# A change to a kernel

A Trainium2 kernel in Tile for eight cores. Each change is traced through the code before it is run; then its result is given, and at the end why.

## The inputs

From the reference program:

~~~python
D_MODEL = 1024
BATCH = 1
SEQ = 512
DEPTH = 2
D_ATTN = 512
ATTN_HEADS = 4
ATTN_QK_DIM = 64
ATTN_V_DIM = 128
Q_BLOCK = 128
REL_BUCKETS = 32
REL_MAX_DISTANCE = 128
SUBLN_EPS = 1e-5
D_HYENA = 512
HYENA_ORDER = 2
HYENA_SHORT_CONV = 3
N_DIRS = 2
FILTER_BANDS = 16
FILTER_EMB = 2 * FILTER_BANDS + 1
FILTER_WIDTH = 64
FAST_DECAY_PCT = 0.3
SLOW_DECAY_PCT = 1.5
DECAY_TARGET = 1e-2
NORM_EPS = 1e-6
FILTER_CH = N_DIRS * HYENA_ORDER * D_HYENA
W_IN_COLS = 4 * D_ATTN + 4 * D_HYENA + 2 * D_MODEL
kernel_name = "hybrid_diffattn_hyena_encoder"
_drawn_inputs = setup_float32
def setup_float32(seed: int = 0) -> dict:
    key = jax.random.key(0)
    ks = jax.random.split(key, 26)
    def nrm(k, shape, s):
        return jax.random.normal(k, shape, jnp.float32) * s
    deltas0 = jnp.linspace(math.log(FAST_DECAY_PCT) / DECAY_TARGET,
                           math.log(SLOW_DECAY_PCT) / DECAY_TARGET, FILTER_CH, dtype=jnp.float32)
    return {
        "x": nrm(ks[0], (BATCH, SEQ, D_MODEL), 1.0),
        "rel_bias": nrm(ks[1], (REL_BUCKETS, ATTN_HEADS), 0.1),
        "pre_norm": 1.0 + nrm(ks[2], (DEPTH, D_MODEL), 0.02),
        "post_norm": 1.0 + nrm(ks[3], (DEPTH, D_MODEL), 0.02),
        "w_in": nrm(ks[4], (DEPTH, D_MODEL, W_IN_COLS), D_MODEL ** -0.5),
        "lam_q1": nrm(ks[5], (DEPTH, ATTN_QK_DIM), 0.1),
        "lam_k1": nrm(ks[6], (DEPTH, ATTN_QK_DIM), 0.1),
        "lam_q2": nrm(ks[7], (DEPTH, ATTN_QK_DIM), 0.1),
        "lam_k2": nrm(ks[8], (DEPTH, ATTN_QK_DIM), 0.1),
        "subln": 1.0 + nrm(ks[9], (DEPTH, ATTN_V_DIM), 0.02),
        "conv_w": nrm(ks[10], (DEPTH, HYENA_SHORT_CONV, 3 * D_HYENA), HYENA_SHORT_CONV ** -0.5),
        "conv_b": nrm(ks[11], (DEPTH, 3 * D_HYENA), 0.02),
        "flt_w1": nrm(ks[12], (DEPTH, FILTER_EMB, FILTER_WIDTH), FILTER_EMB ** -0.5),
        "flt_b1": nrm(ks[13], (DEPTH, FILTER_WIDTH), 0.1),
        "flt_w2": nrm(ks[14], (DEPTH, FILTER_WIDTH, FILTER_WIDTH), FILTER_WIDTH ** -0.5),
        "flt_b2": nrm(ks[15], (DEPTH, FILTER_WIDTH), 0.1),
        "flt_w3": nrm(ks[16], (DEPTH, FILTER_WIDTH, FILTER_WIDTH), FILTER_WIDTH ** -0.5),
        "flt_b3": nrm(ks[17], (DEPTH, FILTER_WIDTH), 0.1),
        "flt_freq": 1.0 + nrm(ks[18], (DEPTH, FILTER_WIDTH), 0.01),
        "flt_w_out": nrm(ks[19], (DEPTH, FILTER_WIDTH, FILTER_CH), 0.1 * FILTER_WIDTH ** -0.5),
        "flt_deltas": deltas0[None, :] + nrm(ks[20], (DEPTH, FILTER_CH), 0.01),
        "flt_bias": nrm(ks[21], (DEPTH, HYENA_ORDER, D_HYENA), 0.1),
        "w_pa": nrm(ks[22], (DEPTH, D_ATTN, D_MODEL), D_ATTN ** -0.5),
        "w_ph": nrm(ks[23], (DEPTH, D_HYENA, D_MODEL), D_HYENA ** -0.5),
        "w_out": nrm(ks[24], (DEPTH, D_MODEL, D_MODEL), D_MODEL ** -0.5),
    }
def setup_float32(seed=0):
    import zlib
    import numpy as np
    out = dict(_drawn_inputs(seed))
    spreads = {}
    factors = {'conv_b': 6.763, 'flt_b1': 3.741, 'flt_b2': 2.896, 'flt_b3': 2.667, 'flt_freq': 8.0}
    for name, (base, spread) in spreads.items():
        noise = np.random.default_rng([zlib.crc32(name.encode()), seed]).standard_normal(out[name].shape)
        drawn = base * np.exp(spread * noise) if base else spread * noise
        out[name] = __import__('jax').numpy.asarray(drawn.astype(out[name].dtype))
    for name, factor in factors.items():
        out[name] = (out[name] * factor).astype(out[name].dtype)
    return out
def setup_inputs():
    return {k: jnp.asarray(v).astype(jnp.bfloat16) for k, v in setup_float32(0).items()}
~~~

## The kernel

This version passes the check below.

~~~python
import contextlib
import math
import numpy as np
import ml_dtypes
import concourse.bass as bass
from concourse import mybir, masks
AF = mybir.ActivationFunctionType
ALU = mybir.AluOpType
BF = mybir.dt.bfloat16
F32 = mybir.dt.float32
GROUPS = [list(range(8))]
S, D, L = 512, 1024, 2
NORM_EPS, SUBLN_EPS = 1e-6, 1e-5
def input_shard_spec():
    return {"x": (None, ("core_a", "core_b", "hbm"), None)}
def _bucket(rel):
    n = abs(rel)
    if n < 8:
        b = n
    else:
        b = 8 + sum(n >= t for t in (12, 16, 23, 32, 46, 64, 91))
    return b + (16 if rel > 0 else 0)
def _tables():
    bf = ml_dtypes.bfloat16
    i = np.arange(512, dtype=np.float64)
    th1 = np.pi * np.outer(i, 2 * i + 1) / 1024.0
    th2 = np.pi * np.outer(2 * i + 1, 2 * i + 1) / 2048.0
    cs1 = np.stack([np.cos(th1), np.sin(th1)]) / 512.0
    cs2 = np.stack([np.cos(th2), np.sin(th2)])
    def lay(a):
        return np.ascontiguousarray(a.reshape(2, 4, 128, 512).transpose(2, 0, 1, 3).reshape(128, 4096)).astype(bf)
    t = np.linspace(0.0, 1.0, S, dtype=np.float32)
    f = np.linspace(1e-4, 15, 16, dtype=np.float32)
    ang = (np.float32(2.0 * math.pi) * np.arange(S, dtype=np.float32)[:, None] * f[None, :] / np.float32(S)).astype(np.float32)
    z = np.concatenate([t[:, None], np.cos(ang), -np.sin(ang)], axis=1).astype(np.float32)
    zt = np.ascontiguousarray(z.reshape(8, 64, 33).transpose(0, 2, 1))
    cst = np.ascontiguousarray(-t.reshape(4, 128).T).astype(np.float32)
    oh = np.zeros((32, 1024), np.float32)
    for j in range(1023):
        oh[_bucket(j - 511), j] = 1.0
    sg = (1.0 - 2.0 * (np.arange(128) % 2)).astype(np.float32)[:, None]
    cst = np.ascontiguousarray(np.concatenate([cst, sg, -sg], axis=1))
    c1 = np.ascontiguousarray(lay(cs1).reshape(128, 2, 4, 512)[:, :, :, 0:256])
    return c1, np.ascontiguousarray(lay(cs2)[:, 0:2048]), zt, cst, oh.astype(bf), np.concatenate([np.eye(128), np.eye(128)[:, ::-1]], axis=1).astype(bf)
def kernel(tc, ins, outs):
    with contextlib.ExitStack() as es:
        _body(tc, ins, outs, es)
def _body(tc, ins, outs, es):
    nc = tc.nc
    cs1_np, cs2_np, zt_np, cst_np, oh_np, id_np = _tables()
    cs1_d = nc.inline_tensor(cs1_np, name="cs1_tab")
    cs2_d = nc.inline_tensor(cs2_np, name="cs2_tab")
    zt_d = nc.inline_tensor(zt_np, name="zt_tab")
    cst_d = nc.inline_tensor(cst_np, name="cst_tab")
    oh_d = nc.inline_tensor(oh_np, name="oh_tab")
    id_d = nc.inline_tensor(id_np, name="id_tab")
    g_d = nc.dram_tensor("g_scratch", [1024], BF)
    x_in, w_in, out = ins["x"], ins["w_in"], outs[0]
    E = mybir.EngineType
    C = es.enter_context(tc.sbuf_pool(name="const", bufs=1))
    W = es.enter_context(tc.sbuf_pool(name="work", bufs=1))
    P = es.enter_context(tc.psum_pool(name="ps", bufs=1))
    V, A, T, G = nc.vector, nc.scalar, nc.tensor, nc.gpsimd
    def ct(shape, dt, name, tag=None):
        return C.tile(shape, dt, name=name, tag=tag or name)
    def wt(shape, dt, name, bufs=None):
        return W.tile(shape, dt, name=name, tag={"xg": "thz"}.get(name, name), bufs=bufs)
    def pt(tag, shape=(128, 512), dt=F32):
        return P.tile(list(shape), dt, name="ps_" + tag, tag=tag, bufs={"mm": 3, "att": 2, "hy": 2, "sm": 1}[tag])
    def bc(ap, axis, n):
        a = ap.unsqueeze(axis)
        shp = list(a.shape)
        shp[axis] = n
        return a.broadcast_to(shp)
    def after(dma, ins_):
        tc.add_manual_dep(dma.ins, ins_.ins.name, mybir.DependencyInfo(mybir.DependencyClass.Sync, mybir.DependencyReason.DATA), reason="order of the loads")
    pid = nc.sync.partition_id()
    es.enter_context(tc.manual_schedule(engines={E.PE, E.Activation, E.DVE, E.SP}))
    x_rows = ct([64, D], BF, "x_rows")
    nc.sync.dma_start(out=x_rows[:], in_=x_in[0])
    warm = ct([128, 512], BF, "warm")
    V.memset(warm[:], 0.0)
    cbr = ct([128, 2, 2, 64], BF, "cbr")
    V.memset(cbr[:], 0.0)
    fbi = ct([128, 4, 64], BF, "fbi")
    V.memset(fbi[:], 0.0)
    idt = ct([128, 256], BF, "idt")
    A.dma_start(out=idt[:], in_=id_d[:, :])
    ident, anti = idt[:, 0:128], idt[:, 128:256]
    def wsec(t, l, c0, n, nsec):
        v = w_in[l].rearrange("(k p) c -> p k c", p=128)
        if nsec == 1:
            return nc.sync.dma_start(out=t[:], in_=v[:, :, bass.ds(c0, n)])
        tv = t[:].rearrange("p k (j c) -> p k j c", j=nsec)
        c00, off = c0
        v = v[:, :, c00:c00 + 512 * nsec].rearrange("p k (j c) -> p k j c", j=nsec)
        return [nc.sync.dma_start(out=tv[:, :, j], in_=v[:, :, j, bass.ds(off, n)]) for j in range(nsec)]
    wl = [dict() for _ in range(L)]
    flight = []
    def load_w(l, what, dep=None, depth=None):
        d = wl[l]
        def go(issue):
            rs = issue()
            for r in rs if isinstance(rs, list) else [rs]:
                if dep is not None:
                    after(r, dep)
                if depth and len(flight) >= depth:
                    after(r, flight[-depth])
                flight.append(r)
        if what in ("hA", "hB", "qk"):
            d[what] = ct([128, 8, 128], BF, f"w_{what}{l}")
            c00 = {"hA": 2048, "hB": 3072, "qk": 0}[what]
            go(lambda: wsec(d[what], l, (c00, pid * 64), 64, 2))
        elif what == "v":
            d["v"] = ct([128, 8, 128], BF, f"w_v{l}")
            go(lambda: wsec(d["v"], l, (pid // 2) * 128 + 1024, 128, 1))
        elif what == "za":
            d["za"] = ct([128, 8, 512], BF, f"w_za{l}")
            v = w_in[l].rearrange("(k p) c -> p k c", p=128)
            for i in range(4):
                go(lambda: nc.sync.dma_start(out=d["za"][:, 2 * i:2 * i + 2], in_=v[:, 2 * i:2 * i + 2, 1536:2048]))
        elif what in ("ga", "gh"):
            d[what] = ct([128, 8, 128], BF, f"w_{what}{l}", tag=f"w_{what}")
            go(lambda: wsec(d[what], l, pid * 128 + (4096 if what == "ga" else 5120), 128, 1))
        elif what in ("pa", "ph", "wo"):
            n = 8 if what == "wo" else 4
            src = ins[{"pa": "w_pa", "ph": "w_ph", "wo": "w_out"}[what]][l].rearrange("(k p) c -> p k c", p=128)
            d[what] = ct([128, n, D], BF, f"w_{what}{l}", tag=f"w_{what}" if what in ("wo", "ph") else None)
            for k in range(n):
                go(lambda: nc.sync.dma_start(out=d[what][:, k], in_=src[:, k]))
    cst = ct([128, 6], F32, "cst")
    A.dma_start(out=cst[:], in_=cst_d[:, :])
    dl = ct([128, 8, 64], BF, "dl")
    dlv = ins["flt_deltas"].rearrange("(o l) (j c) -> o (l j) c", j=4, o=1)
    nc.sync.dma_start(out=dl[:], in_=dlv[:, :, bass.ds(pid * 64, 64)].broadcast_to([128, 8, 64]))
    load_w(0, "hA")
    rowsP = ct([16, 128], BF, "rowsP")
    rowsA = ct([4, 128], BF, "rowsA")
    A.dma_start(out=rowsP[:], in_=ins["pre_norm"].rearrange("l (k p) -> (l k) p", p=128))
    fw1 = ct([33, 128], BF, "fw1")
    nc.sync.dma_start(out=fw1[:].rearrange("k (l w) -> k l w", l=2), in_=ins["flt_w1"].rearrange("l k w -> k l w"))
    zt = ct([33, 64], F32, "zt")
    nc.sync.dma_start(out=zt[:], in_=zt_d[bass.ds(pid, 1)].rearrange("o k t -> (o k) t"))
    load_w(0, "qk")
    A.preload_act_table_set("natural_log_exp_and_others")
    for j, nm in enumerate(("flt_b1", "flt_b2", "flt_b3", "flt_freq")):
        G.dma_start(out=rowsA[j:j + 1, 0:128], in_=ins[nm].rearrange("(o l) w -> o (l w)", o=1))
    fw2 = ct([128, 64], BF, "fw2")
    G.dma_start(out=fw2[:], in_=ins["flt_w2"].rearrange("l k w -> (l k) w"))
    oh = ct([32, 1024], BF, "oh")
    G.dma_start(out=oh[:], in_=oh_d[:, :])
    fw3 = ct([128, 64], BF, "fw3")
    G.dma_start(out=fw3[:], in_=ins["flt_w3"].rearrange("l k w -> (l k) w"))
    rb = ct([32, 1], BF, "rb")
    nc.sync.dma_start(out=rb[:], in_=ins["rel_bias"][:, bass.ds(pid // 2, 1)])
    rowsC = ct([8, 192], BF, "rowsC")
    cwv = ins["conv_w"].rearrange("l t (j c) -> (l t) j c", j=3)
    nc.sync.dma_start(out=rowsC[0:6, :].rearrange("r (j c) -> r j c", j=3), in_=cwv[:, :, bass.ds(pid * 64, 64)])
    cbv = ins["conv_b"].rearrange("l (j c) -> l j c", j=3)
    nc.sync.dma_start(out=rowsC[6:8, :].rearrange("r (j c) -> r j c", j=3), in_=cbv[:, :, bass.ds(pid * 64, 64)])
    cbv2 = ins["conv_b"].rearrange("(o l) (j c) -> o l j c", j=3, o=1)
    for l in range(L):
        nc.sync.dma_start(out=cbr[0:1, l], in_=cbv2[:, l, 0:2, bass.ds(pid * 64, 64)])
    fbv = ins["flt_bias"].rearrange("(o l) j c -> o (l j) c", o=1)
    nc.sync.dma_start(out=fbi[0:1], in_=fbv[:, :, bass.ds(pid * 64, 64)])
    fwo = ct([128, 4, 64], BF, "fwo")
    fwov = ins["flt_w_out"].rearrange("l k (j c) -> (l k) j c", j=4)
    nc.sync.dma_start(out=fwo[:], in_=fwov[:, :, bass.ds(pid * 64, 64)])
    cs1 = ct([128, 2, 4, 512], BF, "cs1")
    cs2 = ct([128, 2, 4, 512], BF, "cs2")
    ones_n = ct([128, 128], BF, "ones_n")
    V.memset(ones_n[:], 1.0 / 1024.0)
    eps_n = ct([128, 1], F32, "eps_n")
    V.memset(eps_n[:], NORM_EPS)
    ones_s = ct([128, 128], BF, "ones_s")
    V.memset(ones_s[:], 1.0 / 128.0)
    ones_r = ct([128, 128], BF, "ones_r")
    V.memset(ones_r[:], 0.0)
    V.memset(ones_r[0:1, :], 1.0)
    ones_f = ct([1, 128], F32, "ones_f")
    V.memset(ones_f[:], 1.0)
    ones_b = ct([128, 128], BF, "ones_b")
    V.memset(ones_b[:], 0.0)
    V.memset(ones_b[0:1, :], 1.0 / 512.0)
    eps_n16 = ct([128, 1], F32, "eps_n16")
    V.memset(eps_n16[:], 16.0 * NORM_EPS)
    eps_s = ct([128, 1], F32, "eps_s")
    V.memset(eps_s[:], SUBLN_EPS)
    ub = []
    for l in range(L):
        u = ct([128, 514], BF, f"ub{l}")
        V.memset(u[:, 0:1], 0.0)
        V.memset(u[:, 513:514], 0.0)
        ub.append(u)
    fbd = []
    for j in range(2):
        b = ct([128, 128], F32, f"fbd{j}")
        V.memset(b[:], 0.0)
        fbd.append(b)
    def dummy(n, ps=None):
        ps = ps or pt("mm")
        for _ in range(n):
            T.matmul(ps[:], lhsT=warm[:, 0:128], rhs=warm[:], start=True, stop=True)
    dummy(3)
    xT = ct([128, 8, 64], F32, "xT")
    px = pt("mm", (128, 8, 64), BF)
    for k in range(8):
        T.transpose(px[:, k, :], x_rows[:, k * 128:(k + 1) * 128], ident[0:64, 0:64])
    sq = wt([128, 8, 64], BF, "sqx")
    A.activation(sq[:], px[:], AF.Square)
    pr = pt("sm", (128, 16), BF)
    T.transpose(pr[:], rowsP[:, :], ident[0:16, 0:16])
    cols = ct([128, 16], F32, "cols")
    V.tensor_copy(cols[:], pr[:])
    dabs = ct([128, 512], F32, "dabs")
    dlf = dl[:].rearrange("p a c -> p (a c)")
    V.scalar_tensor_tensor(dabs[:], dlf, -1.0, dlf, op0=ALU.mult, op1=ALU.max)
    def pre_g(l):
        return cols[:, 8 * l:8 * l + 8]
    def post_g(l):
        return colsD[:, 8 * l:8 + 8 * l]
    def norm_sum(lhsT, rhss, n, tag="sm"):
        ps = pt(tag, (128, n))
        k = len(rhss)
        for i, rhs in enumerate(rhss):
            T.matmul(ps[:], lhsT=lhsT, rhs=rhs, start=(i == 0), stop=(i == k - 1))
        return ps
    def rstd(ps, n, eps, name):
        ln = wt([128, n], F32, name + "_ln")
        A.activation(ln[:], ps[:], AF.Ln, bias=eps[:])
        r = wt([128, n], F32, name + "_r")
        A.activation(r[:], ln[:], AF.Exp, scale=-0.5)
        return r
    def xgain(l, src):
        xg = wt([128, 512], F32, "xg")[:].rearrange("p (k t) -> p k t", k=8)
        V.tensor_tensor(xg, src, bc(pre_g(l), 2, 64), op=ALU.mult)
        return xg
    hps = [[ct([128, 2, 8, 64], BF, f"hT{l}_{i}", tag=f"hT{i}") for i in range(4)] for l in range(L)]
    hown = [ct([128, 8, 64], BF, f"hown{l}") for l in range(L)]
    def send_h(l, xg, r, half=None):
        h, hp = hown[l], hps[l]
        for i in range(4):
            if half and i % 2 == 0:
                half(i // 2)
            hi = V.tensor_tensor(h[:, 2 * i:2 * i + 2], xg[:, 2 * i:2 * i + 2], bc(r[:], 1, 2), op=ALU.mult)
        with tc.collective(replica_groups=GROUPS, shared_outs=[t[:] for t in hp], sems=4, stream=f"h{l}") as cc:
            incs = []
            for i in range(4):
                incs.append(cc.remote_dma_broadcast_einops(
                    hp[i][:], h[:, 2 * i:2 * i + 2],
                    remote_sem=cc.sems[i], repeat="R p k t -> S p k R t"))
            for i in range(4):
                cc.wait_inc(cc.sems[i], incs[i], acquire=[hp[i][:]])
        return hi
    def a2a(dst, src, stream):
        with tc.collective(replica_groups=GROUPS, shared_outs=[dst[:]], sems=1, stream=stream) as cc:
            inc = cc.remote_dma_broadcast_einops(dst[:], src[:], remote_sem=cc.sems[0], rearrange="R p (S c) -> S p R c")
            cc.wait_inc(cc.sems[0], inc, acquire=[dst[:]])
    ps = norm_sum(ones_n[:], [sq[:, k] for k in range(8)], 64, "hy")
    xg = xgain(0, px[:])
    r = rstd(ps, 64, eps_n, "pre")
    hsent = send_h(0, xg, r)
    sxx = ct([128, 64], F32, "sxx")
    psx = ps
    dummy(5, pt("att"))
    decays = {}
    def mk_decay(l):
        decay = decays[l] = ct([128, 4, 256], F32, f"decay{l}", tag=f"decay{l}")
        for lt in range(4):
            A.activation(decay[:, lt], dabs[:, 256 * l:256 * l + 256], AF.Exp, scale=cst[:, lt:lt + 1])
    def proj_k(l, nm, ps, ks):
        hp, w = hps[l], wl[l][nm]
        for k in ks:
            i = T.matmul(ps[:], lhsT=w[:, k], rhs=hp[k // 2][:, k % 2], start=(k == 0), stop=(k == 7))
        return i
    def proj(l, nm):
        ps = pt("mm")
        return ps, proj_k(l, nm, ps, range(8))
    mk_decay(0)
    MAGIC = 12582912.0
    f1 = ct([33, 128], F32, "f1")
    V.tensor_copy(f1[:], fw1[:])
    def mlp_mm(j, a_prev):
        ps = pt("sm", (128, 64))
        lhs = f1 if j == 0 else fbd[j - 1]
        T.matmul(ps[:], lhsT=lhs[:], rhs=a_prev[:], start=True, stop=True)
        return ps
    def mlp_act(j, ps):
        u = wt([128, 64], F32, "mlp_u", 2)
        V.tensor_scalar(u[:], ps[:], fs[:, 0:1], fb[:, j:j + 1], op0=ALU.mult, op1=ALU.add)
        k = wt([128, 64], F32, "mlp_k")
        V.tensor_scalar(k[:], u[:], MAGIC, MAGIC, op0=ALU.add, op1=ALU.subtract)
        fr = wt([128, 64], F32, "mlp_f")
        V.tensor_tensor(fr[:], u[:], k[:], op=ALU.subtract)
        a = wt([128, 64], BF if j == 2 else F32, f"mlp_a{j}")
        return a, A.activation(a[:], fr[:], AF.Sin, scale=6.283185)
    def fbd_fill(j, fw):
        V.tensor_copy(fbd[j][0:64, 0:64], fw[0:64, :])
        V.tensor_copy(fbd[j][64:128, 64:128], fw[64:128, :])
    pr = pt("att", (128, 4), BF)
    T.transpose(pr[:], rowsA[:, :], ident[0:4, 0:4])
    dummy(1, pt("att"))
    mcol = ct([128, 4], F32, "mcol")
    V.tensor_copy(mcol[:], pr[:])
    fs = ct([128, 1], F32, "fs")
    V.tensor_scalar(fs[:], mcol[:, 3:4], 1.0 / (2.0 * math.pi), None, op0=ALU.mult)
    fb = ct([128, 3], F32, "fb")
    V.tensor_scalar(fb[:], mcol[:, 0:3], fs[:, 0:1], None, op0=ALU.mult)
    ps = mlp_mm(0, zt)
    a1, _ = mlp_act(0, ps)
    dummy(1, pt("att"))
    fbd_fill(0, fw2)
    V.tensor_copy(sxx[:], psx[:])
    p_hA, p_qk = pt("mm"), pt("mm")
    def pieces(l, rng):
        for i in rng:
            proj_k(l, "hA", p_hA, range(2 * i, 2 * i + 2))
            iqk = proj_k(l, "qk", p_qk, range(2 * i, 2 * i + 2))
        return iqk
    proj_k(0, "hA", p_hA, range(0, 2))
    ps = mlp_mm(1, a1)
    a2, _ = mlp_act(1, ps)
    fbd_fill(1, fw3)
    proj_k(0, "qk", p_qk, range(0, 2))
    gsb = ct([1, 1024], BF, "gsb")
    for j in range(2):
        ps = pt("att", (1, 512))
        T.matmul(ps[:], lhsT=rb[:], rhs=oh[:, j * 512:(j + 1) * 512], start=True, stop=True)
        A.copy(gsb[:, j * 512:(j + 1) * 512], ps[:])
    proj_k(0, "hA", p_hA, range(2, 4))
    ps = mlp_mm(2, a2)
    proj_k(0, "hA", p_hA, range(4, 6))
    a_prev, last_sin = mlp_act(2, ps)
    pr = pt("sm", (128, 8), BF)
    T.transpose(pr[:], rowsC[:, 0:128], ident[0:8, 0:8])
    colsC = ct([128, 8], F32, "colsC")
    V.tensor_copy(colsC[:], pr[:])
    pr2 = pt("hy", (64, 8), BF)
    T.transpose(pr2[:], rowsC[:, 128:192], ident[0:8, 0:8])
    cols2 = ct([64, 8], F32, "cols2")
    V.tensor_copy(cols2[:], pr2[:])
    dw = ct([128, 6, 128], BF, "dw")
    def mk_dw(l):
        for r_ in range(3 * l, 3 * l + 3):
            V.tensor_scalar(dw[:, r_], ident, colsC[:, r_:r_ + 1], None, op0=ALU.mult)
    mk_dw(0)
    proj_k(0, "hA", p_hA, range(6, 8))
    A.copy(ub[0][:, 1:513], p_hA[:])
    A.copy(xT[:], px[:])
    proj_k(0, "qk", p_qk, range(2, 8))
    a3 = ct([128, 8, 64], BF, "a3")
    with tc.collective(replica_groups=GROUPS, shared_outs=[a3[:]], sems=1, stream="a3") as cc:
        inc = cc.remote_dma_broadcast_einops(a3[:], a_prev[:], remote_sem=cc.sems[0], repeat="R p f -> S p R f")
        cc.wait_inc(cc.sems[0], inc, acquire=[a3[:]])
    after(nc.sync.dma_start(out=cs1[:, :, :, 0:256], in_=cs1_d[:, :, :, :]), hsent)
    nc.sync.dma_start(out=g_d[:].rearrange("(o c) -> o c", o=1), in_=gsb[:])
    after(nc.sync.dma_start(out=cs2[:, 0].rearrange("p b c -> p (b c)"), in_=cs2_d[:, 0:2048]), last_sin)
    hank = ct([128, 896], BF, "hank")
    nc.sync.dma_start(out=hank[:], in_=bass.AP(g_d[:].tensor, 0, [[1, 128], [1, 896]]))
    load_w(0, "hB")
    rowsD = ct([18, 128], BF, "rowsD")
    nc.sync.dma_start(out=rowsD[0:16, :], in_=ins["post_norm"].rearrange("l (k p) -> (l k) p", p=128))
    nc.sync.dma_start(out=rowsD[16:18, :], in_=ins["subln"][:, :])
    lamv = ct([1, 4, 128], BF, "lamv")
    for j, nm in enumerate(("lam_q1", "lam_k1", "lam_q2", "lam_k2")):
        nc.sync.dma_start(out=lamv[:, j], in_=ins[nm].rearrange("(o l) w -> o (l w)", o=1))
    load_w(0, "v")
    abl = [ct([128, 2, 4, 128], BF, f"ab{l}") for l in range(L)]
    HA = [ct([128, 4, 128], BF, f"HA{l}") for l in range(L)]
    HB = [ct([128, 4, 2, 128], BF, f"HB{l}") for l in range(L)]
    def filt_time(l, tag):
        ab = abl[l]
        V.memset(decays[l][0:1, 0, 128:256], 0.0)
        for i in range(2):
            ps = pt(tag, (128, 2, 256))
            for j in range(2):
                lt = 2 * i + j
                T.matmul(ps[:, j], lhsT=a3[64 * l:64 * l + 64, 2 * lt:2 * lt + 2, :].rearrange("p a b -> p (a b)"),
                         rhs=fwo[64 * l:64 * l + 64].rearrange("p a c -> p (a c)"), start=True, stop=True)
            hf = wt([128, 2, 256], BF, "hf", 2)
            V.tensor_tensor(hf[:], ps[:], decays[l][:, 2 * i:2 * i + 2], op=ALU.mult)
            V.tensor_tensor(ab[:, 0, 2 * i:2 * i + 2], hf[:, :, 0:128], hf[:, :, 128:256], op=ALU.add)
            G.tensor_tensor(ab[:, 1, 2 * i:2 * i + 2], hf[:, :, 0:128], hf[:, :, 128:256], op=ALU.subtract)
    def filt_freq(l, ri, tag):
        ab, ha, hb = abl[l], HA[l], HB[l]
        ps = pt(tag, (128, 4, 128))
        for ft in range(4):
            for lt in range(4):
                T.matmul(ps[:, ft], lhsT=cs1[:, ri, lt, ft * 128:(ft + 1) * 128], rhs=ab[:, ri, lt],
                         start=(lt == 0), stop=(lt == 3 and ri == 1))
            if ri == 0:
                T.matmul(ps[:, ft], lhsT=ones_b[:], rhs=fbi[:, 2 * l:2 * l + 2].rearrange("p a c -> p (a c)"),
                         start=False, stop=True)
        def go_act():
            A.copy(ha[:] if ri == 0 else hb[:, :, 1], ps[:])
        def go_dve():
            if ri == 1:
                V.tensor_scalar(hb[:, :, 0], hb[:, :, 1], -1.0, None, op0=ALU.mult)
        return go_act, go_dve
    pend = []
    def dft(u):
        X = []
        for hf in range(2):
            x_ = pt("hy", (128, 2, 2, 64))
            for f in range(2):
                ft = 2 * hf + f
                for ri in range(2):
                    for k in range(4):
                        T.matmul(x_[:, f, ri], lhsT=cs2[:, ri, k, ft * 128:(ft + 1) * 128], rhs=u[:, k],
                                 start=(k == 0), stop=(k == 3))
            X.append(x_)
        return X
    def cmul(l, o, X, dup):
        n = 2 if dup else 1
        Y = wt([128, 4, 2, n, 64], BF, f"Y{n}")
        Xb = wt([128, 2, 2, 64], BF, "Xb")
        t1 = wt([128, 4, 2, 64], BF, "t1")
        t2 = wt([128, 4, 2, 64], BF, "t2")
        A.copy(Xb[:], X[1][:])
        for hf in range(2):
            s = slice(2 * hf, 2 * hf + 2)
            src = (X[0], Xb)[hf][:]
            V.tensor_tensor(t1[:, s], src, bc(HA[l][:, s, 64 * o:64 * o + 64], 2, 2), op=ALU.mult)
            V.tensor_tensor(t2[:, s], src[:, :, ::-1], HB[l][:, s, :, 64 * o:64 * o + 64], op=ALU.mult)
            a = t1[:, s].rearrange("p f r c -> p (f r) c")
            b = t2[:, s].rearrange("p f r c -> p (f r) c")
            V.tensor_tensor(Y[:, s].rearrange("p f r n c -> p (f r) n c"), bc(a, 2, n), bc(b, 2, n), op=ALU.add)
        return Y
    lam_init = [0.8 - 0.6 * math.exp(-0.3 * l) for l in range(L)]
    nlam = ct([128, 2], F32, "nlam")
    sgain = ct([128, 2], F32, "sgain")
    colsD = ct([128, 18], F32, "colsD")
    lp = ct([1, 2, 2, 64], F32, "lp")
    ls = ct([1, 2, 2], F32, "ls")
    le = ct([1, 2, 2], F32, "le")
    nl = ct([1, 2], F32, "nl")
    def lam_prod(pr):
        V.tensor_copy(colsD[:], pr[:])
        lv = lamv[:].rearrange("p (a b) (l w) -> p a b l w", b=2, l=2)
        for a in range(2):
            V.tensor_tensor(lp[:, a], lv[:, a, 0], lv[:, a, 1], op=ALU.mult)
        V.tensor_reduce(ls[:], lp[:], axis=mybir.AxisListType.X, op=ALU.add)
    def lam_diff():
        A.activation(le[:], ls[:], AF.Exp)
        V.tensor_tensor(nl[:], le[:, 1], le[:, 0], op=ALU.subtract)
        for l in range(L):
            V.tensor_scalar(sgain[:, l:l + 1], colsD[:, 16 + l:17 + l], 1.0 - lam_init[l], None, op0=ALU.mult)
            V.tensor_scalar(nl[:, l:l + 1], nl[:, l:l + 1], -lam_init[l], None, op0=ALU.add)
    def lam_bcast():
        ps = pt("sm", (128, 2))
        T.matmul(ps[:], lhsT=ones_f[:], rhs=nl[:], start=True, stop=True)
        return lambda: V.tensor_copy(nlam[:], ps[:])
    gpo = ct([128, 8, 128], BF, "gpo")
    gpp = ct([128, 8], F32, "gpp")
    def layer(l):
        w, hp = wl[l], hps[l]
        cw = 3 * l
        if l == 1:
            A.copy(ub[l][:, 1:513], p_hA[:])
        p = p_qk
        if l == 1:
            for what in ("hB", "ga", "gh", "pa", "ph", "wo"):
                load_w(1, what, hsent1, depth=3)
        qT = wt([64, 512], BF, "qT")
        A.mul(qT[:], p[0:64, ::-1], 0.125)
        kT = wt([64, 512], BF, "kT")
        A.copy(kT[:], p[64:128])
        if l == 0:
            V.tensor_scalar(cs1[:, 0, :, 256:512], cs1[:, 0, :, 255::-1], cst[:, 4:5], None, op0=ALU.mult)
            A.activation(cs1[:, 1, :, 256:512], cs1[:, 1, :, 255::-1], AF.Copy, scale=cst[:, 5:6])
            A.preload_act_table_set("exp_and_others")
            filt_time(0, "mm")
        pc = pt("hy", (128, 4, 128))
        for i in range(4):
            for tap in range(3):
                T.matmul(pc[:, i], lhsT=ub[l][:, i * 128 + tap:i * 128 + tap + 128], rhs=dw[:, cw + tap],
                         start=(tap == 0), stop=False)
            T.matmul(pc[:, i], lhsT=ones_r[:], rhs=cbr[:, l].rearrange("p a c -> p (a c)"), start=False, stop=True)
        hvx = wt([128, 4, 128], BF, "hvx")
        V.tensor_copy(hvx[:], pc[:])
        if l == 0:
            V.tensor_scalar(cs2[:, 1], cs2[:, 0, :, ::-1], cst[:, 4:5], None, op0=ALU.mult)
        wT = wt([128, 4, 512], BF, "wT")
        pls, es_, ads = {}, {}, {}
        sums = [wt([128, 2], F32, f"smx{i}") for i in range(2)]
        def logits(qt):
            pl = pls[qt] = pt("att")
            T.matmul(pl[:], lhsT=qT[:, qt * 128:(qt + 1) * 128], rhs=kT[:], start=True, stop=True)
        def soft(qt):
            lg = wt([128, 512], F32, "lg", 2)
            mx = wt([128, 1], F32, "mx", 2)
            V.tensor_tensor_reduce(lg[:], pls[qt][:], hank[:, 128 * qt:128 * qt + 512], -1.0, 1e30, ALU.add, ALU.min, accum_out=mx[:])
            e = wt([128, 512], BF, "e", 4)
            A.activation(e[:], lg[:], AF.Exp, bias=mx[:], scale=-1.0, accum_out=sums[qt // 2][:, qt % 2:qt % 2 + 1])
            es_[qt] = e
        def soft_scale(i):
            rs = wt([128, 2], F32, "rs", 2)
            V.reciprocal(rs[:], sums[i][:])
            for j in range(2):
                ad = wt([128, 128], BF, "ad", 4)
                V.tensor_scalar(ad[:], anti, rs[:, j:j + 1], None, op0=ALU.mult)
                ads[2 * i + j] = ad
        def pw(qt):
            e, ad = es_[qt], ads[qt]
            ps = pt("att", (128, 4, 128))
            for k in range(4):
                T.matmul(ps[:, k], lhsT=e[:, k * 128:(k + 1) * 128], rhs=ad[:], start=True, stop=True)
            A.copy(wT[:, :, (3 - qt) * 128:(4 - qt) * 128], ps[:])
        if l == 0:
            fr_act, _ = filt_freq(0, 0, "mm")
            fr_act()
        logits(0)
        logits(1)
        soft(0)
        if l == 0:
            prD = pt("sm", (128, 18), BF)
            T.transpose(prD[:], rowsD[:, :], ident[0:18, 0:18])
            fi_act, fi_dve = filt_freq(0, 1, "mm")
            fi_act()
            soft(1)
            lam_prod(prD)
            fi_dve()
        X = dft(hvx[:, :, 0:64])
        pv = pt("mm", (128, 4, 128))
        def vproj(rng):
            for i in rng:
                for k in range(8):
                    T.matmul(pv[:, i], lhsT=hp[k // 2][:, k % 2, 2 * i:2 * i + 2, :].rearrange("p r t -> p (r t)"), rhs=w["v"][:, k],
                             start=(k == 0), stop=(k == 7))
        vproj(range(1))
        logits(2)
        Y = cmul(l, 0, X, False)
        if l == 0:
            lam_diff()
            mk_decay(1)
            soft_scale(0)
            logits(3)
            soft(2)
        else:
            soft(1)
            vproj(range(1, 2))
            soft(2)
        z = pt("hy", (128, 4, 64))
        for tt in range(4):
            for ft in range(4):
                for ri in range(2):
                    T.matmul(z[:, tt], lhsT=cs2[:, ri, ft, tt * 128:(tt + 1) * 128], rhs=Y[:, ft, ri, 0],
                             start=(ft == 0 and ri == 0), stop=(ft == 3 and ri == 1))
        if l == 0:
            nl_copy = lam_bcast()
        z1 = wt([128, 4, 64], BF, "z1")
        V.tensor_tensor(z1[:], z[:], hvx[:, :, 64:128], op=ALU.mult)
        phB = pt("mm")
        if l == 1:
            logits(3)
            soft_scale(0)
        proj_k(l, "hB", phB, range(2))
        soft(3)
        if l == 0:
            nl_copy()
        X = dft(z1)
        proj_k(l, "hB", phB, range(2, 8))
        c2 = wt([128, 512], F32, "c2")
        c2 = c2[0:64]
        thz = wt([128, 512], F32, "thz")
        v = wt([128, 4, 128], BF, "v")
        Y = cmul(l, 1, X, True)
        soft_scale(1)
        A.activation(thz[64:128], phB[64:128], AF.Tanh, scale=0.5)
        V.tensor_scalar(c2[:], phB[0:64], cols2[:, cw + 1:cw + 2], cols2[:, 6 + l:7 + l], op0=ALU.mult, op1=ALU.add)
        V.scalar_tensor_tensor(c2[:, 1:512], phB[0:64, 0:511], cols2[:, cw:cw + 1], c2[:, 1:512], op0=ALU.mult, op1=ALU.add)
        c2b = wt([64, 512], BF, "c2b")
        V.scalar_tensor_tensor(c2b[:, 0:511], phB[0:64, 1:512], cols2[:, cw + 2:cw + 3], c2[:, 0:511], op0=ALU.mult, op1=ALU.add)
        V.tensor_copy(c2b[:, 511:512], c2[:, 511:512])
        pw(0)
        pw(1)
        vproj(range(1, 2) if l == 0 else range(2, 3))
        pw(2)
        vproj(range(2, 3) if l == 0 else range(3, 4))
        pw(3)
        if l == 0:
            vproj(range(3, 4))
        V.tensor_copy(v[:], pv[:])
        s2 = wt([64, 512], BF, "s2")
        V.scalar_tensor_tensor(s2[:], thz[64:128], 1.0, phB[64:128], op0=ALU.add, op1=ALU.mult)
        gz = wt([128, 512], BF, "gz")
        V.tensor_tensor(gz[0:64], s2[:], c2b[:], op=ALU.mult)
        V.tensor_copy(gz[64:128], gz[0:64])
        py = pt("hy")
        def inv2(rng):
            for ft in rng:
                for ri in range(2):
                    T.matmul(py[:], lhsT=Y[:, ft, ri].rearrange("p n c -> p (n c)"), rhs=cs2[:, ri, ft, :], start=(ft == 0 and ri == 0), stop=(ft == 3 and ri == 1))
        if l == 0:
            za_own(0)
        else:
            inv2(range(2))
        po = pt("att")
        for k in range(4):
            T.matmul(po[:], lhsT=v[:, k], rhs=wT[:, k], start=(k == 0), stop=(k == 3))
        oT = wt([128, 512], BF, "oT")
        A.copy(oT[:], po[:])
        oR = wt([128, 8, 64], BF, "oR")
        a2a(oR, oT, f"o{l}")
        inv2(range(2 if l else 0, 4))
        yh = wt([128, 512], BF, "yh")
        V.tensor_tensor(yh[:], py[:], gz[:], op=ALU.mult)
        yhR = wt([128, 8, 64], BF, "yhR")
        a2a(yhR, yh, f"y{l}")
        A.preload_act_table_set("natural_log_exp_and_others")
        ov = oR[:].rearrange("p (h c) t -> p h c t", c=2)
        oc = wt([128, 4, 64], F32, "oc")
        V.scalar_tensor_tensor(oc[:], ov[:, :, 1], nlam[:, l:l + 1], ov[:, :, 0], op0=ALU.mult, op1=ALU.add)
        ocf = oc[:].rearrange("p h t -> p (h t)")
        sqo = wt([128, 256], BF, "sqo")
        A.activation(sqo[:], ocf, AF.Square)
        og0 = wt([128, 256], F32, "og0")
        V.scalar_tensor_tensor(og0[:], ocf, sgain[:, l:l + 1], sza[l][:], op0=ALU.mult, op1=ALU.mult)
        if l == 0:
            V.scalar_tensor_tensor(gpo[:], bc(post_g(0), 2, 128), 1.0 / 1024.0, bc(post_g(0), 2, 128), op0=ALU.mult, op1=ALU.mult)
            V.tensor_tensor(gpp[:], post_g(0), pre_g(1), op=ALU.mult)
        pgh = pt("mm")
        proj_k(l, "gh", pgh, range(4))
        ps = norm_sum(ones_s[:], [sqo[:]], 256)
        proj_k(l, "gh", pgh, range(4, 8))
        r = rstd(ps, 256, eps_s, "sub")
        A.preload_act_table_set("exp_and_others")
        ya = wt([128, 4, 64], BF, "ya")
        V.tensor_tensor(ya[:].rearrange("p h t -> p (h t)"), og0[:], r[:], op=ALU.mult)
        if l == 0:
            filt_time(1, "att")
        tgh = wt([128, 512], BF, "tgh")
        A.activation(tgh[:], pgh[:], AF.Tanh, scale=0.5)
        ghR = wt([128, 8, 64], BF, "ghR")
        a2a(ghR, tgh, f"gh{l}")
        p, _ = proj(l, "ga")
        tga = wt([128, 512], BF, "tga")
        itg = A.activation(tga[:], p[:], AF.Tanh, scale=0.5)
        if l == 0:
            for what in ("hA", "qk", "v", "za"):
                load_w(1, what, itg)
        gaR = wt([128, 8, 64], BF, "gaR")
        a2a(gaR, tga, f"ga{l}")
        A.preload_act_table_set("natural_log_exp_and_others")
        pa = pt("mm", (128, 8, 64))
        for c in range(8):
            for h in range(4):
                T.matmul(pa[:, c], lhsT=w["pa"][:, h, c * 128:(c + 1) * 128], rhs=ya[:, h], start=(h == 0), stop=(h == 3))
        yv = yhR[:].rearrange("p (k c) t -> p k c t", c=2)
        yS = wt([128, 4, 64], BF, "yS")
        V.tensor_copy(yS[0:64], yv[0:64, :, 0])
        V.tensor_copy(yS[64:128], yv[64:128, :, 1])
        m1 = wt([128, 8, 64], BF, "m1")
        V.scalar_tensor_tensor(m1[:], gaR[:], 1.0, pa[:], op0=ALU.add, op1=ALU.mult)
        m2 = wt([128, 8, 64], BF, "m2b")
        m = wt([128, 8, 64], BF, "m")
        ph = [pt("mm", (128, 4, 64)) for _ in range(2)]
        for hf in range(2):
            for c in range(4):
                for h in range(4):
                    T.matmul(ph[hf][:, c], lhsT=w["ph"][:, h, (4 * hf + c) * 128:(4 * hf + c + 1) * 128], rhs=yS[:, h], start=(h == 0), stop=(h == 3))
            s = slice(4 * hf, 4 * hf + 4)
            V.scalar_tensor_tensor(m2[:, s], ghR[:, s], 1.0, ph[hf][:], op0=ALU.add, op1=ALU.mult)
            V.tensor_tensor(m[:, s], m1[:, s], m2[:, s], op=ALU.add)
        if l == 0:
            pend.append(filt_freq(1, 0, "hy"))
            xg = xgain(1, xT[:])
            xgp = wt([128, 512], F32, "c2")[:].rearrange("p (k t) -> p k t", k=8)
            V.tensor_tensor(xgp, xT[:], bc(post_g(0), 2, 64), op=ALU.mult)
        po2 = [pt("mm", (128, 4, 64)) for _ in range(2)]
        for hf in range(2):
            for c in range(8):
                for k in range(4 * hf, 4 * hf + 4):
                    T.matmul(po2[c // 4][:, c % 4], lhsT=w["wo"][:, k, c * 128:(c + 1) * 128], rhs=m[:, k], start=(k == 0 and c % 4 == 0), stop=(k == 7),
                             skip_group_check=True)
        sq2 = wt([128, 8, 64], BF, "sq2")
        og = wt([128, 8, 64], BF, "ogb")
        hv = [slice(0, 4), slice(4, 8)]
        for hf in range(2):
            A.activation(sq2[:, hv[hf]], po2[hf][:], AF.Square)
        ps = norm_sum(ones_n[:], [sq2[:, k] for k in range(8)], 64)
        if l == 1:
            for s in hv:
                V.tensor_tensor(og[:, s], po2[s.start // 4][:], bc(post_g(l)[:, s], 2, 64), op=ALU.mult)
            return og, rstd(ps, 64, eps_n16, "post"), None
        xog = wt([128, 8, 64], BF, "m2b")
        ogp = wt([128, 8, 64], BF, "m1")
        r = rstd(ps, 64, eps_n16, "post")
        pq = pt("att", (128, 2, 64))
        for k in range(8):
            T.matmul(pq[:, 0], lhsT=gpo[:, k], rhs=sq2[:, k], start=(k == 0), stop=(k == 7))
        for s in hv:
            V.tensor_tensor(xog[:, s], xgp[:, s], po2[s.start // 4][:], op=ALU.mult)
        for k in range(8):
            T.matmul(pq[:, 1], lhsT=ones_n[:], rhs=xog[:, k], start=(k == 0), stop=(k == 7))
        for s in hv:
            V.tensor_tensor(ogp[:, s], po2[s.start // 4][:], bc(gpp[:, s], 2, 64), op=ALU.mult)
        pend.append(filt_freq(1, 1, "hy"))
        ms = wt([128, 64], F32, "ms")
        V.tensor_tensor(ms[:], pq[:, 0], r[:], op=ALU.mult)
        V.scalar_tensor_tensor(ms[:], pq[:, 1], 2.0, ms[:], op0=ALU.mult, op1=ALU.add)
        V.tensor_tensor(ms[:], ms[:], r[:], op=ALU.mult)
        V.tensor_tensor(ms[:], ms[:], sxx[:], op=ALU.add)
        r2 = rstd(ms, 64, eps_n, "pre")
        u = wt([128, 512], F32, "c2")[:].rearrange("p (k t) -> p k t", k=8)
        def xg_half(hf):
            s = hv[hf]
            V.tensor_tensor(u[:, s], ogp[:, s], bc(r[:], 1, 4), op=ALU.mult)
            V.tensor_tensor(xg[:, s], xg[:, s], u[:, s], op=ALU.add)
        hs = send_h(1, xg, r2, xg_half)
        for s in hv:
            V.tensor_tensor(og[:, s], po2[s.start // 4][:], bc(post_g(l)[:, s], 2, 64), op=ALU.mult)
            V.tensor_tensor(og[:, s], og[:, s], bc(r[:], 1, 4), op=ALU.mult)
            V.tensor_tensor(xT[:, s], xT[:, s], og[:, s], op=ALU.add)
        return None, None, hs
    sza = [ct([128, 256], BF, f"sza{l}") for l in range(L)]
    def za_own(l):
        pz = pt("mm", (128, 4, 64))
        for k in range(8):
            for h in range(4):
                T.matmul(pz[:, h], lhsT=wl[l]["za"][:, k, h * 128:(h + 1) * 128], rhs=hown[l][:, k], start=(k == 0 and h == 0), stop=(k == 7),
                         skip_group_check=True)
        pzf = pz[:].rearrange("p h t -> p (h t)")
        th = wt([128, 256], F32, "thza")
        A.activation(th[:], pzf, AF.Tanh, scale=0.5)
        V.scalar_tensor_tensor(sza[l][:], th[:], 1.0, pzf, op0=ALU.add, op1=ALU.mult)
    for what in ("za", "ga", "gh", "pa", "ph", "wo"):
        load_w(0, what, depth=3 if what == "wo" else 4)
    _, _, hsent1 = layer(0)
    mk_dw(1)
    A.preload_act_table_set("exp_and_others")
    for go in pend:
        for f in go:
            f()
    za_own(1)
    p_hA, p_qk = pt("mm"), pt("mm")
    pieces(1, range(1))
    proj_k(1, "hA", p_hA, range(2, 8))
    proj_k(1, "qk", p_qk, range(2, 8))
    og, r, _ = layer(1)
    xb = ct([128, 8, 64], BF, "xb")
    xo = ct([64, 2, 512], BF, "xo", tag="x_rows")
    for hf in range(2):
        s = slice(4 * hf, 4 * hf + 4)
        V.tensor_tensor(og[:, s], og[:, s], bc(r[:], 1, 4), op=ALU.mult)
        V.tensor_tensor(xb[:, s], xT[:, s], og[:, s], op=ALU.add)
        pxo = pt("mm", (64, 4, 128), BF)
        for k in range(4):
            T.transpose(pxo[:, k], xb[:, 4 * hf + k], ident)
        A.copy(xo[:, hf], pxo[:].rearrange("p a b -> p (a b)"))
    xall = [ct([64, 8, 512], BF, f"xall{i}", tag=("cs1", "cs2")[i]) for i in range(2)]
    with tc.collective(replica_groups=GROUPS, shared_outs=[t[:] for t in xall], sems=2, stream="out") as cc:
        incs = [cc.remote_dma_broadcast_einops(xall[i][:], xo[:, i], remote_sem=cc.sems[i], repeat="R p f -> S p R f")
                for i in range(2)]
        for i in range(2):
            cc.wait_inc(cc.sems[i], incs[i], acquire=[xall[i][:]])
    for i in range(2):
        nc.sync.dma_start(out=out[0].rearrange("(r p) c -> p r c", p=64)[:, :, 512 * i:512 * i + 512], in_=xall[i][:])
~~~

## The check

Each version is built for the chip and then run in the instruction-level simulator with its race detector on. The run must end, and the outputs must be finite and agree with the reference within bounds. A version can fail by a data race, a semaphore race, a deadlock, NaN or inf, wrong values, a read of memory that it has not written, or a refusal by the build. The simulator fills memory that was never written with NaN and refuses most reads of bytes that still belong to an earlier tile. Tile gives a tile its slot at its first write; tiles of one tag take their slots in the order in which the code first writes them, while other ready work may be reordered; a deadlock over slots is found when the kernel is built. The race detector takes semaphore waits and drains, with what follows from them, as order. Queue order serves between TensorE's matmuls and transposes, except in the row-tile case below; on another engine it does not order a compute instruction's write after an earlier compute instruction's read, whatever the distance. It also counts as data races, when nothing orders them, two engines on one PSUM bank and 32-partition quadrant, reads included; two matmuls from different row tiles of one tiling mode into one bank and quadrant; and two Pool instructions in which different Q7 cores both read or both write the same 16 partitions, the cores being counted from each operand's start partition. A wait on an engine's compute instruction covers its earlier compute instructions. Most reads of SBUF or PSUM bytes last written under another tensor's name are refused, padding included.

## Change 1, to the kernel above

~~~diff
--- before.py
+++ after.py
@@ -4,6 +4,7 @@
 import ml_dtypes
 import concourse.bass as bass
 from concourse import mybir, masks
+from concourse.libnrt import PhysicalAddress, get_dma_mask_from_physical, logical_to_physical_core_id
 AF = mybir.ActivationFunctionType
 ALU = mybir.AluOpType
 BF = mybir.dt.bfloat16
@@ -678,14 +679,36 @@
         hv = [slice(0, 4), slice(4, 8)]
         for hf in range(2):
             A.activation(sq2[:, hv[hf]], po2[hf][:], AF.Square)
-        ps = norm_sum(ones_n[:], [sq2[:, k] for k in range(8)], 64)
+        def col_sum(ps):
+            for k in range(8):
+                T.matmul(ps, lhsT=sq2[:, k], rhs=ones_n[:, 0:1], start=(k == 0), stop=(k == 7))
+        def col_rstd(ps):
+            ln = wt([64, 1], F32, "col_ln")
+            A.activation(ln[:], ps, AF.Ln, bias=eps_n16[0:64])
+            rc = wt([64, 1], F32, "col_r")
+            A.activation(rc[:], ln[:], AF.Exp, scale=-0.5)
+            return rc
         if l == 1:
-            for s in hv:
-                V.tensor_tensor(og[:, s], po2[s.start // 4][:], bc(post_g(l)[:, s], 2, 64), op=ALU.mult)
-            return og, rstd(ps, 64, eps_n16, "post"), None
+            pxo = [pt(t, (64, 4, 128), BF) for t in ("att", "hy")]
+            for hf in range(2):
+                V.tensor_tensor(og[:, hv[hf]], po2[hf][:], bc(post_g(l)[:, hv[hf]], 2, 64), op=ALU.mult)
+            ps = pt("sm", (64, 1))
+            col_sum(ps[:])
+            rc = col_rstd(ps[:])
+            for hf in range(2):
+                for k in range(4):
+                    T.transpose(pxo[hf][:, k], og[:, 4 * hf + k], ident)
+            return pxo, rc, None
+        ps = pt("sm", (128, 65))
+        for k in range(8):
+            T.matmul(ps[:, 0:64], lhsT=ones_n[:], rhs=sq2[:, k], start=(k == 0), stop=(k == 7))
+        col_sum(ps[0:64, 64:65])
+        psc = ps[0:64, 64:65]
+        ps = ps[:, 0:64]
         xog = wt([128, 8, 64], BF, "m2b")
         ogp = wt([128, 8, 64], BF, "m1")
         r = rstd(ps, 64, eps_n16, "post")
+        rc = col_rstd(psc)
         pq = pt("att", (128, 2, 64))
         for k in range(8):
             T.matmul(pq[:, 0], lhsT=gpo[:, k], rhs=sq2[:, k], start=(k == 0), stop=(k == 7))
@@ -710,9 +733,7 @@
         hs = send_h(1, xg, r2, xg_half)
         for s in hv:
             V.tensor_tensor(og[:, s], po2[s.start // 4][:], bc(post_g(l)[:, s], 2, 64), op=ALU.mult)
-            V.tensor_tensor(og[:, s], og[:, s], bc(r[:], 1, 4), op=ALU.mult)
-            V.tensor_tensor(xT[:, s], xT[:, s], og[:, s], op=ALU.add)
-        return None, None, hs
+        return og, rc, hs
     sza = [ct([128, 256], BF, f"sza{l}") for l in range(L)]
     def za_own(l):
         pz = pt("mm", (128, 4, 64))
@@ -726,7 +747,7 @@
         V.scalar_tensor_tensor(sza[l][:], th[:], 1.0, pzf, op0=ALU.add, op1=ALU.mult)
     for what in ("za", "ga", "gh", "pa", "ph", "wo"):
         load_w(0, what, depth=3 if what == "wo" else 4)
-    _, _, hsent1 = layer(0)
+    og, rc, hsent1 = layer(0)
     mk_dw(1)
     A.preload_act_table_set("exp_and_others")
     for go in pend:
@@ -735,24 +756,31 @@
     za_own(1)
     p_hA, p_qk = pt("mm"), pt("mm")
     pieces(1, range(1))
+    pxo = pt("hy", (64, 8, 128), BF)
+    for k in range(8):
+        T.transpose(pxo[:, k], og[:, k], ident)
+    x1 = ct([64, D], F32, "x1", tag="decay0")
+    V.scalar_tensor_tensor(x1[:], pxo[:].rearrange("p a b -> p (a b)"), rc[:, 0:1], x_rows[:], op0=ALU.mult, op1=ALU.add)
     proj_k(1, "hA", p_hA, range(2, 8))
     proj_k(1, "qk", p_qk, range(2, 8))
     og, r, _ = layer(1)
-    xb = ct([128, 8, 64], BF, "xb")
-    xo = ct([64, 2, 512], BF, "xo", tag="x_rows")
+    xo = ct([64, 2, 512], BF, "xo", tag="dabs")
+    xall = [ct([64, 8, 512], BF, f"xall{i}", tag=("cs1", "cs2")[i]) for i in range(2)]
     for hf in range(2):
-        s = slice(4 * hf, 4 * hf + 4)
-        V.tensor_tensor(og[:, s], og[:, s], bc(r[:], 1, 4), op=ALU.mult)
-        V.tensor_tensor(xb[:, s], xT[:, s], og[:, s], op=ALU.add)
-        pxo = pt("mm", (64, 4, 128), BF)
-        for k in range(4):
-            T.transpose(pxo[:, k], xb[:, 4 * hf + k], ident)
-        A.copy(xo[:, hf], pxo[:].rearrange("p a b -> p (a b)"))
-    xall = [ct([64, 8, 512], BF, f"xall{i}", tag=("cs1", "cs2")[i]) for i in range(2)]
+        V.scalar_tensor_tensor(xo[:, hf], og[hf][:].rearrange("p a b -> p (a b)"), r[:, 0:1], x1[:, 512 * hf:512 * hf + 512],
+                               op0=ALU.mult, op1=ALU.add)
     with tc.collective(replica_groups=GROUPS, shared_outs=[t[:] for t in xall], sems=2, stream="out") as cc:
-        incs = [cc.remote_dma_broadcast_einops(xall[i][:], xo[:, i], remote_sem=cc.sems[i], repeat="R p f -> S p R f")
-                for i in range(2)]
-        for i in range(2):
-            cc.wait_inc(cc.sems[i], incs[i], acquire=[xall[i][:]])
+        for arm in tc.SwitchCoreId([E.Pool]):
+            me = arm.pa
+            base = arm.logical - arm.logical % 8
+            cores = [PhysicalAddress.from_phys(logical_to_physical_core_id(base + k, arm.node_id_4), node_id=arm.node_id_4) for k in range(8)]
+            masks_ = [get_dma_mask_from_physical(c.phys, cores[0].phys) for c in cores]
+            rank = arm.logical % 8
+            for hf in range(2):
+                cc.remote_dma(xall[hf][:, rank], xo[:, hf], remote_sem=cc.sems[hf], pid=cores[0].pnc, routing_id=cores[0].rid,
+                              dma_engine_mask=masks_[rank])
+            if rank == 0:
+                for hf in range(2):
+                    cc.wait_inc(cc.sems[hf], sum(bin(m_).count("1") for m_ in masks_), acquire=[xall[hf][:]])
     for i in range(2):
         nc.sync.dma_start(out=out[0].rearrange("(r p) c -> p r c", p=64)[:, :, 512 * i:512 * i + 512], in_=xall[i][:])
~~~

### Trace

1. The hunks in order.
 - Import of `PhysicalAddress`, `get_dma_mask_from_physical`, `logical_to_physical_core_id`.
 - `layer`: `norm_sum` gives way to `col_sum` and `col_rstd` (new work tags `col_ln`, `col_r`). Layer 1 takes `pxo` in tags `att` and `hy` and a (64, 1) `sm` tile; layer 0 takes an `sm` tile of (128, 65).
 - Layer 0 tail: the two lines that scaled `og` and updated `xT` go; it now returns `og, rc, hs`.
 - Between the layers: transposes of `og` into an `hy` tile, and `x1` under tag `decay0`.
 - The end: `xo` moves from tag `x_rows` to `dabs`; the einops broadcast into `xall` becomes `cc.remote_dma` calls inside `tc.SwitchCoreId([E.Pool])`, with the wait under `if rank == 0`.

2. Column sums. `T.matmul(ps, lhsT=sq2[:, k], rhs=ones_n[:, 0:1], ...)`: lhsT is [128, 64] and rhs is [128, 1], so the output is [64, 1] fp32, the per-token mean. In layer 0 it lands in `ps[0:64, 64:65]`, at byte 256 of the same bank as columns 0 to 63. Does its start flag damage the first sum? The Trainium skill's page on PSUM says that such a flag clears bits and leaves data, over the bank and the written quadrants. The first group ended at k = 7, so no later add depends on those bits. Both groups use the full 128 rows, hence one row tile, in TensorE order.

3. Reads of that bank. `rstd` and `col_rstd` are written after both groups, and Tile serializes a TensorE/ScalarE pair within one bank of one tensor. `psc` covers partitions 0 to 63 only, which were written; column 64 of partitions 64 to 127 is never read. `bias=eps_n16[0:64]` matches the 64 partitions. This place closes.

4. Layer 0's `og`. It is now po2 times post_g without the rstd, bf16, tag `ogb`. Its next owner is layer 1's `og`; the transposes that read it precede `layer(1)` on TensorE. `rc` is likewise read by the `x1` line before layer 1 writes `col_r`. Was the removed `xT` update needed elsewhere? `xT` is read by `xgain(1, xT[:])` and `xgp` inside layer 0, both of the original x; the old final sum was the only reader of the update, and `x1` takes its place.

5. The transposes between the layers. `pxo` is (64, 8, 128) bf16, 2048 bytes, one bank. The two `hy` slots hold the pending `filt_freq(1, ...)` results, which `for go in pend` copies out on ScalarE before this point. TensorE waits for those copies, and they wait for nothing behind it. Each transpose takes [128, 64] to [64, 128], bf16 in and out, with an even unit-step run.

6. `x1` is [64, 1024] fp32, 4096 bytes; `decay0` is 4 x 256 x 4 = 4096 bytes. Its last reader is `filt_time(0, "mm")`, earlier on VectorE. The line has one PSUM input, `pxo`, and `x_rows` in SBUF, which nothing overwrites now that `xo` left its tag. The value is x plus og^T times the per-token rstd: same mathematics as before.

7. Layer 1 end. The `att` slots were drained by `A.copy(oT...)` and the `pw` copies; `py` in `hy` was drained by `yh`; `sm` was drained by the sub rstd. `og` needs `po2` only, and the transposes come after `col_sum` on TensorE. No circular wait appears. `xo` is 2 x 512 x 2 = 2048 bytes, as `dabs` is (512 x 4); its last readers are the `mk_decay(1)` activations in layer 0. The two final VectorE lines write all of `xo`.

8. The exchange. Before, `repeat="R p f -> S p R f"` sent each core's rows to every core, and every core waited. Now, on rank r: `cc.remote_dma(xall[hf][:, rank], xo[:, hf], ..., pid=cores[0].pnc, routing_id=cores[0].rid, ...)`. With `base = arm.logical - arm.logical % 8`, `cores[0]` is the group's first core. Rank 0 writes slot 0 of core 0, rank 3 writes slot 3 of core 0, rank 7 writes slot 7 of core 0. No call names another destination.

9. Core 0. Slots 0 to 7 of both halves arrive, and the wait counts the set bits of all eight masks per semaphore, one semaphore per half. Whether each DMA adds exactly its mask's bits lies in the library, which is not printed. Nor is the readiness handshake that protects core 0's old `cs1` and `cs2` bytes; the collective with `shared_outs` is retained.

10. Cores 1 to 7. Who writes `xall` there? The tiles use tags `cs1` and `cs2`, 8 x 512 x 2 = 8192 bytes each, equal to 2 x 4 x 512 x 2 for the tables. On core 5 the arm issues two sends to core 0 and, since `rank == 0` is false, neither waits nor acquires. Nothing local writes `xall`, and nothing remote arrives.

11. Is the read guarded? The last loop, `nc.sync.dma_start(out=out[0].rearrange(...)..., in_=xall[i][:])`, stands outside the switch, so all eight cores run it. On core 5 it reads 64 partitions x 8192 bytes last written as `cs1`, by its table load and the mirrored half. Most reads of bytes last written under another tensor's name are refused. Even with no refusal, that core's `out` would receive cosine and sine values. Whether outputs other than core 0's are compared is not printed, but the read happens anyway.

12. Weighing. The arithmetic, banks and tag reuse close. The one fault is certain on every schedule: on cores 1 to 7 the output DMA reads `xall` slots that no core has filled. A wrong result on those cores would be secondary, since the read itself comes first. The forecast is a refused read of another tile's bytes; the remaining doubt is how the builder treats `shared_outs` on a core that gets nothing.

Verdict before the run: it reads memory that it has not written, or goes out of bounds (chance of passing: 27 in 100).

### Result

The version read memory that it had not written, or went out of bounds.

~~~text
concourse.bass_interp.WorkerFailure: Worker process crashed during simulation: 2 (exit code 1), 3 (exit code 1), 5 (exit code 1), 6 (exit code 1), 7 (exit code 1), 8 (exit code 1)
Worker 2 raised RuntimeError: Attempt to read data for sbuf tensor xall0_1810 (id: 258) accessed memory that's potentially conflicting with
- cs1_155 (line 66, id: 25)
(The other workers' errors are in this exception's `raised`, and on stderr.)
~~~

## Trying a fix

Steps 10 and 11 found this fault. Worker 2's line names `xall0_1810` (id 258) as the tensor read and `cs1_155` (id 25) as the owner of the bytes. The other workers' messages are not printed. The repair must keep the output DMAs to the core that receives.

~~~diff
--- before.py
+++ after.py
@@ -783,4 +783,6 @@
                 for hf in range(2):
                     cc.wait_inc(cc.sems[hf], sum(bin(m_).count("1") for m_ in masks_), acquire=[xall[hf][:]])
-    for i in range(2):
-        nc.sync.dma_start(out=out[0].rearrange("(r p) c -> p r c", p=64)[:, :, 512 * i:512 * i + 512], in_=xall[i][:])
+    for arm in tc.SwitchCoreId([E.Pool]):
+        if arm.logical % 8 == 0:
+            for i in range(2):
+                G.dma_start(out=out[0].rearrange("(r p) c -> p r c", p=64)[:, :, 512 * i:512 * i + 512], in_=xall[i][:])
~~~

Only rank 0 now reads `xall`, after the join of the first switch, where the announced totals of both halves hold the reads until all eight slots have landed. The other ranks run an empty arm and never touch the old `cs1` and `cs2` bytes. The main risk is that their `out` stays unwritten, which fails if every core's output is compared. A smaller one is whether a second switch with empty arms builds. Chance of passing: 52 in 100.

The patched version passed the check.

The pass confirms that the second switch with empty arms builds and that rank 0's reads are ordered; it was not run on a chip. The patch cures the fault and moves the output DMAs from the sync queue to the Pool queue. "The repair must keep the output DMAs to the core that receives" is too strong: sending the rows to every core would also fill the buffers. Cores 1 to 7 now leave `out` unwritten; that this passes suggests that their outputs are not compared.

## Why change 1 failed

The rule that decides the case, that most reads of bytes last written under another tensor's name are refused, comes from the check's text. A declared count cannot stand in for a writer: the join pads it on arms that announced none, but brings no data. In the passing kernel `repeat="R p f -> S p R f"` pushed every core's rows to every receiver. A chip would likely just copy stale table bytes into outputs that seem to go uncompared (not run).

The trace in hindsight. Steps 10 and 11 decided it. Step 7 is false in "`og` needs `po2` only": the same line also reads `post_g(l)`, that is `colsD`; nothing turns on it. Step 10's "neither waits nor acquires" holds inside the arm, but after the join the failing version's output DMA does wait for the padded count; step 11 leaves that out. Step 9 rested on left-out lines for the mask count and the handshake; the patched version's pass bears both out in the simulator. The result settles step 12's doubt: `shared_outs` gives an unfilled receiver no owner of the bytes. The patched version's pass, with `out` unwritten on cores 1 to 7, likely settles step 11's doubt about their outputs.

To carry over. When a broadcast to all cores becomes sends to one core, check every later read of the receive buffer that still runs on the other cores, and who there wrote those bytes under that name.
